# A change to a kernel

A Trainium2 kernel in raw Bass. Each change is traced through the code before it is run; then its result is given, and at the end why.

## The inputs

From the reference program:

~~~python
D_MODEL = 1024
BATCH = 1
SEQ = 1024
DEPTH = 1
N_MEM = 256
Q_BLOCK = 128
RMS_EPS = 1e-6
NEG_INF = -1e30
ROPE_THETA = 10000.0
POS_OFFSET_MAX = 1024
DIFF_HEADS = 8
DIFF_HALF_DIM = 32
DIFF_V_DIM = 2 * DIFF_HALF_DIM
DIFF_QK_WIDTH = DIFF_HEADS * 2 * DIFF_HALF_DIM
DIFF_WIDTH = DIFF_HEADS * DIFF_V_DIM
MLA_HEADS = 8
MLA_Q_RANK = 256
MLA_KV_RANK = 128
MLA_NOPE_DIM = 64
MLA_ROPE_DIM = 32
MLA_QK_DIM = MLA_NOPE_DIM + MLA_ROPE_DIM
MLA_V_DIM = 64
MLA_WIDTH = MLA_HEADS * MLA_V_DIM
MIX_WIDTH = DIFF_WIDTH + MLA_WIDTH
IN_SPLITS = (DIFF_QK_WIDTH,
             2 * DIFF_QK_WIDTH,
             2 * DIFF_QK_WIDTH + DIFF_WIDTH,
             2 * DIFF_QK_WIDTH + DIFF_WIDTH + MLA_Q_RANK,
             2 * DIFF_QK_WIDTH + DIFF_WIDTH + MLA_Q_RANK + MLA_KV_RANK)
IN_PROJ_WIDTH = IN_SPLITS[-1] + MLA_ROPE_DIM
MEM_HEADS = 4
MEM_HEAD_DIM = 128
MEM_WIDTH = MEM_HEADS * MEM_HEAD_DIM
N_GROUPS = 4
EXPERTS_PER_GROUP = 8
N_EXPERTS = N_GROUPS * EXPERTS_PER_GROUP
def setup_inputs(seed=0):
    out = dict(first_inputs(seed))
    for name, value in second_inputs(seed + 1).items():
        if name != "x":
            out[name + "_2"] = value
    return out
def setup_inputs(seed=0):
    import zlib
    import numpy as np
    out = dict(_drawn_inputs(seed))
    spreads = {}
    factors = {'diff_lambda_k2': 7.369,
     'norm_cross_g': 5.804,
     'norm_mem_g': 4.333,
     'b_group_router': 11.488,
     'b_expert_router': 3.342,
     'fox_q_gain_2': 7.179,
     'fox_k_gain_2': 8.0,
     'mlstm_i_bias_2': 200.0,
     'mlstm_h_gain_2': 4.057,
     'swa_q_gain_2': 8.0,
     'swa_k_gain_2': 8.0,
     'swa_sinks_2': 200.0,
     'rel_bias_2': 3.206}
    for name, (base, spread) in spreads.items():
        noise = np.random.default_rng([zlib.crc32(name.encode()), seed]).standard_normal(out[name].shape)
        drawn = base * np.exp(spread * noise) if base else spread * noise
        out[name] = jnp.asarray(drawn.astype(out[name].dtype))
    for name, factor in factors.items():
        out[name] = (out[name] * factor).astype(out[name].dtype)
    return out
~~~

## The kernel

This version passes the check below. Parts that the changes do not touch are left out, as marked.

~~~python
from contextlib import ExitStack
import numpy as np
import concourse.bass as bass
from concourse import mybir
F32 = mybir.dt.float32
F32R = mybir.dt.float32r
I32 = mybir.dt.int32
U32 = mybir.dt.uint32
ALU = mybir.AluOpType
ACT = mybir.ActivationFunctionType
AX = mybir.AxisListType.X
P = 128
S = 1024
D = 1024
ST = S // P
# ... lines 16 to 41 left out
HD = 64
# ... lines 43 to 205 left out
    steps(0, per_round, before=False, own=True)
# ... lines 207 to 210 left out
def norm_turn(k, phase, X, tiles, gain, HT, rows_out=None, rows_gain=None, save=None):
    nc = k.nc
    pairs = tiles // 2
    with k.phase() as ctx:
        junk = [k.sb(f"{phase}_junk{b}", [P, D], ctx=ctx) for b in range(2)]
        scaled = [k.sb(f"{phase}_scaled{b}", [P, D], ctx=ctx) for b in range(2)]
# ... lines 217 to 228 left out
        def _(act):
# ... lines 230 to 239 left out
            def scale_rows(i, b, t):
# ... lines 241 to 243 left out
                nc.scalar.activation(scaled[b][:], row_of(X, t), ACT.Copy,
# ... lines 245 to 295 left out
        if rows_out is not None:
# ... lines 297 to 299 left out
            def _(pool):
                pool.sem_inc(rows_made, 2)
                pool.wait_ge(row_gain_in, 16)
                with pool.Fori(0, pairs) as i:
                    for b in range(2):
                        pool.wait_ge(scaled_ready, 2 * i + b + 1)
                        pool.wait_ge(kept[b], 16 * i + 16)
                        nc.gpsimd.tensor_tensor(gained[b][:].rearrange(by_chunk, c=KD), scaled[b][:].rearrange(in_order, c=KD),
# ... lines 308 to 318 left out
        def _(pe):
            pe.sem_inc(turns, 2)
            with pe.Fori(0, pairs) as i:
                for b in range(2):
# ... lines 323 to 325 left out
                    for c in range(KD):
                        last = nc.tensor.transpose(turned[b][:, c, :], scaled[b][:, c * P:(c + 1) * P], k.ident[:])
# ... lines 328 to 330 left out
def project_rows(k, phase, w, n_chunks, src, kc, dest, scale=1.0, gain=None, tokens=S, low=None, column_scale=None):
    nc = k.nc
    to_dram = not isinstance(dest, tuple)
    with k.phase() as ctx:
# ... lines 335 to 376 left out
        def _(pe):
# ... lines 378 to 380 left out
            def multiply(j, b, r, sum_last):
                pe.wait_ge(*((split, 2 * j + 2 + 4) if paired else (w_in[b], 16 * r + 16)))
                pe.wait_ge(evacuated, j + 1)
                for c in range(kc):
                    if c == 2 and sum_last:
                        sum_squares(j - 1)
                    for at in range(0, tokens, HALF):
                        to = min(at + HALF, tokens)
                        last = add_product(nc, acc[b][:, at:to], part(weights[b], slice(None), c, slice(None)),
                                           part(src, slice(None), c, slice(at, to)), c == 0, c == kc - 1)
                last.then_inc(products, 1)
# ... lines 392 to 398 left out
            if gain is None:
                chunks(pe, lambda j, b, r: multiply(j, b, r, False))
            else:
                multiply(0, 0, 0, False)
                multiply(1, 1, 0, True)
                chunks(pe, lambda j, b, r: multiply(j, b, r, True), start=1)
# ... lines 405 to 658 left out
def first_tokens(k, H, vd):
    nc = k.nc
    RING = 7
    with k.phase() as ctx:
# ... lines 663 to 667 left out
        scaled = [k.sb(f"ft_scaled{b}", [P, D], ctx=ctx) for b in range(2)]
# ... lines 669 to 745 left out
        def _(pe):
            def turn_rows(t):
# ... lines 748 to 750 left out
                for c in range(KD):
                    last = nc.tensor.transpose(turned[t % 2][:, c, :], scaled[t % 2][:, c * P:(c + 1) * P], k.ident[:])
# ... lines 753 to 790 left out
        def _(act):
# ... lines 792 to 802 left out
            def scale_rows(t):
# ... lines 804 to 806 left out
                nc.scalar.activation(scaled[t % 2][:], k.X[:, t, :], ACT.Copy, scale=k.rstd[:, t:t + 1]).then_inc(scales, 1)
# ... lines 808 to 902 left out
def first_rows(k, H, vm, heads):
    nc = k.nc
    N, N_LATENT, KPE, FIRST_DIFF, HEADS_BEHIND = 12, 3, 3, 4, 5
    scale = MLA_QK ** -0.5
    with k.phase() as ctx:
# ... lines 908 to 930 left out
        (w_in0, w_in1, lams_in, latents_in, highs, lows, products, squared, sums, meaned, rooted, latent_made, kpe_made, kpe_stored,
         stage_highs, stage_lows, stored0, stored1, low_stored, head_products, nopes, q_made, q_stored0, q_stored1, values,
         consts_made, cols_turned, dots, lam_exp, angle_made, vm_products) = k.sems(
            "fr", "w_in0 w_in1 lams_in latents_in highs lows products squared sums meaned rooted latent_made kpe_made kpe_stored "
            "stage_highs stage_lows stored0 stored1 low_stored head_products nopes q_made q_stored0 q_stored1 values "
# ... lines 936 to 943 left out
        def left(j):
            return (squared, j + 1) if j < N_LATENT else (kpe_made, 3) if j == KPE else (
                (stage_lows, j - FIRST_DIFF + 1) if j < N else (values, 2 * (j - N) + 2))
# ... lines 947 to 1131 left out
        def _(dve):
# ... lines 1133 to 1193 left out
            def value_rows(u):
                dve.wait_ge(vm_products, u + 1)
                for n in range(2):
                    v.tensor_copy(vm[:, 2 * u + n, :], acc[u % 2][:, n * HALF:(n + 1) * HALF]).then_inc(values, 1)
# ... lines 1198 to 1244 left out
def twin_attention(k, heads, vd, vm, mix):
    nc = k.nc
    N = DIFF_HEADS * ST
    with k.phase() as ctx:
# ... lines 1249 to 1261 left out
        products, shifted, diff_exps, latent_exps, weighed, mixed, turns, copied, values, inverted, scaled, first_highs, first_lows, latent_highs, latent_lows = k.sems(
            "twin", "products shifted diff_exps latent_exps weighed mixed turns copied values inverted scaled first_highs first_lows latent_highs latent_lows")
# ... lines 1264 to 1297 left out
        def _(pe):
# ... lines 1299 to 1324 left out
            def multiply(kind, n):
                h, t = n // ST, tile_of(kind, n)
                out, V = (diff_out, vd) if kind == "diff" else (latent_out, vm)
                if n % ST == 0 and h:
                    pe.wait_ge(scaled, 2 * (h - 1) + (2 if kind == "diff" else 1))
                for p in pieces_of(kind, n):
                    _, _, start, end = pieces[p]
                    pe.wait_ge(copied, p + 1)
                    for c in range(start, end):
                        last = nc.tensor.matmul(out[:, t, :], turned_sb[p % 4][:, c - start, :],
                                                V[:, c, h * HD:(h + 1) * HD], start=(c == 0), stop=(c == t))
                    last.then_inc(values, 1)
            for n in range(N + 3):
                if n < N:
                    score(n, 0)
                if n >= 3:
                    multiply("diff", n - 3)
                if n < N:
                    score(n, 1)
                if 2 <= n <= N + 1:
                    turn_probs("diff", n - 2)
                    multiply("latent", n - 2)
# ... lines 1347 to 1351 left out
        def _(dve):
# ... lines 1353 to 1383 left out
            def scale_head(h, kind):
                m, out, col = (0, diff_out, 0) if kind == "diff" else (2, latent_out, DIFF_W)
                which = 0 if kind == "diff" else 1
                dve.wait_ge(values, last_piece[kind, h * ST + ST - 1] + 1)
                if h:
                    dve.wait_ge(scaled, 2 * (h - 1) + 2 - which)
                nc.vector.reciprocal(inverse[:, which, :], sums[:, m, h % 2, :]).then_inc(inverted, 1)
                dve.wait_ge(inverted, 2 * h + 2 - which)
                nc.vector.tensor_tensor(mix[:, :, col + h * HD:col + (h + 1) * HD], out[:, :, :],
                                        inverse[:, which, :].rearrange("p (t o) -> p t o", o=1).broadcast_to([P, ST, HD]),
                                        ALU.mult).then_inc(scaled, 1)
# ... lines 1395 to 1398 left out
            for n in range(N + 3):
                if n < N:
                    shift(n, 0)
                if n % ST == 2 and n > ST:
                    scale_head(n // ST - 1, "latent")
                    scale_head(n // ST - 1, "diff")
# ... lines 1405 to 1411 left out
        def _(act):
# ... lines 1413 to 1422 left out
            def copy_turned(kind, n):
                for p in pieces_of(kind, n):
                    _, _, start, end = pieces[p]
                    act.wait_ge(turns, p + 1)
                    if p >= 4:
                        act.wait_ge(values, p - 3)
# ... lines 1429 to 1446 left out
def mixed_queries(k, qt, mem_t, W, memory, w, factor, gain):
# ... lines 1448 to 1450 left out
    with k.phase() as ctx:
# ... lines 1452 to 1462 left out
        scaled = k.sb("mix_scaled", [P, D], ctx=ctx)
        raw = [*(qt[:, n, :] for n in range(4)), scaled[:]]
# ... lines 1465 to 1496 left out
        def _(pe):
# ... lines 1498 to 1515 left out
            def turn_out(t):
                pe.wait_ge(scaled_out, t + 1)
                pe.wait_ge(lows_out, t)
                for c in range(KD):
                    last = nc.tensor.transpose(turned_out[:, c, :], scaled[:, c * P:(c + 1) * P], k.ident[:])
# ... lines 1521 to 1560 left out
        def _(act):
# ... lines 1562 to 1589 left out
            def norm_out(t):
# ... lines 1591 to 1600 left out
                nc.scalar.activation(scaled[:], k.X[:, t, :], ACT.Copy, scale=k.rstd[:, t:t + 1]).then_inc(scaled_out, 1)
# ... lines 1602 to 1668 left out
        def _(dve):
# ... lines 1670 to 1729 left out
            def memory_means():
# ... lines 1731 to 1733 left out
                nc.vector.tensor_tensor_reduce(out=scaled[:], in0=mem[:, 1, :],
# ... lines 1735 to 1801 left out
def memory_tiles(k, qt, mem_t, gained, memory, logits):
# ... lines 1803 to 1805 left out
    with k.phase() as ctx:
# ... lines 1807 to 1819 left out
        scaled = [k.sb(f"cross_scaled{n}", [P, D], ctx=ctx) for n in range(2)]
# ... lines 1821 to 1828 left out
        (k_products, k_copied, v_products, v_copied, w_highs, w_lows, router_in, row_gain_in, scored, maxed, shifted, exps, summed, weighed,
         p_turns, p_copied, values, head_highs, head_lows, products, added, squares, means, roots, rstds, scaled_rows, turns,
         normed_cols, routed, routed_out, rows_made, kept0) = k.sems(
            "cross", "k_products k_copied v_products v_copied w_highs w_lows router_in row_gain_in scored maxed shifted exps summed weighed "
            "p_turns p_copied values head_highs head_lows products added squares means roots rstds scaled_rows turns "
# ... lines 1834 to 1863 left out
        def _(pool):
            pool.wait_ge(row_gain_in, 16)
            pool.wait_ge(v_products, 1)
            for t in range(ST):
# ... lines 1868 to 1870 left out
                nc.gpsimd.tensor_tensor(by_chunk(gained[:, t % 2, :]), in_order(scaled[t % 2][:]), in_order(row_gain[:]),
                                        ALU.mult).then_inc(rows_made, 1)
        @block.tensor
        def _(pe):
# ... lines 1875 to 1903 left out
            def multiply(t):
                pe.wait_ge(p_copied, t + 1)
                pe.wait_ge(v_copied, 1)
                for h in range(MEM_HEADS):
                    for c in range(2):
                        last = nc.tensor.matmul(head_cols[:, h, :], vm[:, c, h * MEM_HD:(h + 1) * MEM_HD],
                                                pt[:, 2 * h + c, :], start=(c == 0), stop=(c == 1))
                last.then_inc(values, 1)
# ... lines 1912 to 1923 left out
            def turn_rows(t):
                pe.wait_ge(scaled_rows, t + 1)
                pe.wait_ge(normed_cols, t)
                for c in range(KD):
                    last = nc.tensor.transpose(turned[:, c, :], scaled[t % 2][:, c * P:(c + 1) * P], k.ident[:])
# ... lines 1929 to 1940 left out
            for i in range(1, ST + 3):
# ... lines 1942 to 1947 left out
                if 1 <= i <= ST:
                    multiply(i - 1)
# ... lines 1950 to 1954 left out
        def _(act):
# ... lines 1956 to 1962 left out
            def copy_probs(t):
                act.wait_ge(p_turns, t + 1)
                act.wait_ge(values, t)
# ... lines 1966 to 1969 left out
            def head_high(t):
                act.wait_ge(values, t + 1)
# ... lines 1972 to 1976 left out
            def scale_rows(t):
# ... lines 1978 to 1981 left out
                nc.scalar.activation(scaled[t % 2][:], k.X[:, t, :], ACT.Copy, scale=k.rstd[:, t:t + 1]).then_inc(scaled_rows, 1)
# ... lines 1983 to 2276 left out
    N = len(SEQUENCE)
# ... lines 2278 to 2528 left out
def mixer_ahead(k):
    with ExitStack() as ahead:
# ... lines 2531 to 2533 left out
        sb("fox_y", [P, 2, S])
# ... lines 2535 to 2557 left out
def mixer_rows(k, HT, vm, biases, sinks, spare, raw, first_lower):
# ... lines 2559 to 2562 left out
    chunks = [("gates", None, None, 0)]
# ... lines 2564 to 2567 left out
    N = len(chunks)
# ... lines 2569 to 2573 left out
    with k.phase() as ctx:
# ... lines 2575 to 2784 left out
        def _(act):
# ... lines 2786 to 2790 left out
            def leave(j):
                kind, _, _, m = chunks[j]
                act.wait_ge(products, j + 1)
                if kind == "gates":
# ... lines 2795 to 2952 left out
def swiglu_up(k, hidden, HT, w_next, early, up_first, ready):
# ... lines 2954 to 2956 left out
    with k.phase() as ctx:
# ... lines 2958 to 3107 left out
        def _(dve):
# ... lines 3109 to 3113 left out
            def add_up():
                dve.wait_ge(k.up_weights_in, 32)
                nc.vector.tensor_tensor(sums[0][:, :, :], block_of(0, 2), block_of(0, 3), ALU.add).then_inc(w_sums, 1)
# ... lines 3117 to 3187 left out
            add_up()
# ... lines 3189 to 3226 left out
def gated_attention(k, HT, v2, vm, biases, sinks, fox_y, ml_y, swa_y, first_gates, lower):
    nc = k.nc
    HEADS, N = 4, SLOTS
# ... lines 3230 to 3232 left out
    with k.phase() as ctx:
# ... lines 3234 to 3258 left out
        (head_in0, head_in1, row_in0, row_in1, mo_in, conv_in, conv_stored, highs, lows, gate_products,
         evacuated, products, turns, copied, values, shifted, exps, masked, made, scaled, sunk, squared, meaned,
         rooted, normed, y_turns, y_copied, y_gained, conv_made) = k.sems(
            "ga", "head_in0 head_in1 row_in0 row_in1 mo_in conv_in conv_stored highs lows gate_products "
            "evacuated products turns copied values shifted exps masked made scaled sunk squared meaned "
# ... lines 3264 to 3269 left out
        rows_a = k.X[:, 0:2, :].rearrange("p a (t n) -> p (a t) n", n=4 * HD)
# ... lines 3271 to 3283 left out
        def kind_of(n):
            return "fox" if n < 4 * ST else "lstm" if n < 8 * ST else "window"
# ... lines 3286 to 3293 left out
        def first(n):
            return max(n % ST - 1, 0) if kind_of(n) == "window" else 0
# ... lines 3296 to 3308 left out
        BURSTS = N + 3
        bounds = [N_GATE * PART * i // BURSTS for i in range(BURSTS + 1)]
        ends = [max(i for i in range(BURSTS) if bounds[i] <= q * PART + PART - 1) - 1 for q in range(N_GATE)]
# ... lines 3312 to 3323 left out
        made_blocks = [y.rearrange("p a (b n) -> p (a b) n", n=HALF) for y in (swa_y[:, 2:4, :], fox_y[:, :, :])]
# ... lines 3325 to 3328 left out
            for at in (0, PART // 2):
                swap_parts.append((n, slice(c.start + at, c.start + at + PART // 2), tokens))
                if n < 2:
                    made_parts.append(made_blocks[n][:, at:at + PART // 2, :])
        swap_of = {S2_T2: 2, S1_T1: 4, A22_T4: 6, S3_T3: 8}
        def quarter(m, a):
            n, chunks = place[a]
            if m % 2 and a in (A11, A22):
                return raw_odd[:, n, :, :]
            return raw[:, n, chunks, :] if m else first_gates[n][:, chunks, :]
        def quarter_in(m, a):
            if m == 0:
                return k.first_gate_in, 32
            if a in (A12, A21):
                return quarters_in[a], 16 * m
            return (quarters_in[a + 4 if a == A11 else a + 2], 16 * (m // 2 + 1)) if m % 2 else (quarters_in[a], 16 * (m // 2))
        def rows_of(m, n):
            j = m % PAIRS + n * PAIRS
            return j % 4 * D + j // 4 * P
        def sums_of(m, count):
            return 2 * m + count if m < PAIRS else 2 * PAIRS + 3 * (m - PAIRS) + count
        def adds_of(m, count):
            return 3 * m + count if m < PAIRS else 3 * PAIRS + 4 * (m - PAIRS) + count
        def first_of(m):
            return 4 * m if m < PAIRS else TURN + 3 * (m - PAIRS)
        def tile_for(m, i):
            return {S2_T2: 2, A12_B21: 3, S3_T3: 3, A22_T4: 2}.get(i, m % 2)
        def stored_before(m, i):
            p = m % PAIRS
            if i in (A11_B11, S1_T1, S4_B22):
                return 16 * (p // 2 + (PAIRS // 2 if m >= PAIRS else 0))
            return 16 * (p + (PAIRS if m >= PAIRS else 0))
        def evacuation(q):
            m, i = gate_order[q]
# ... lines 3363 to 3369 stand in the diff
        y_at = {group[5]: i for i, group in enumerate(y_groups)}
        def y_evacuated(i):
            kinds = [group[0] for group in y_groups[0:i + 1]]
            gained = kinds.count("lstm")
            return (y_gained, gained) if kinds[-1] == "lstm" else (y_copied, i + 1 - gained)
        conv_load = {66: 0, 77: 1}
        conv_step = {72 + 10 * c + i: (c, i) for c in range(2) for i in range(5)}
        conv_u, conv_out, conv_b = (swa_y[:, c, :] for c in (1, 2, 3))
        row_load = (31, 33, 40, 48)
        END = N + 5
        @block.sync
        def _(sp):
            def load_head(g):
                h, b = g % 4 if g < 8 else g - 8, g % 2
                if g >= 2:
                    sp.wait_ge(products, ST * (g - 1))
                if g == 8:
                    sp.wait_ge(exps, 7 * ST)
                if g == 12:
                    sp.wait_ge(values, 8 * ST)
                own, other, other_low, own_again = own_of(g), other_of(g), other_low_of(g), own_again_of(g)
                if g < 4:
                    highs_of, lows_of, own_at, other_at = k.scratch["fox_qk"], k.scratch["fox_qk_low"], h * HD, 256 + h * HD
                elif g < 8:
                    highs_of, lows_of = plain[C_MQ - C_CU:, :], k.scratch["lstm_qk_low"]
                    own_at, other_at = (HEADS + h) * HD, h * HD
                else:
                    highs_of, lows_of, own_at, other_at = k.scratch["swa_qk"], k.scratch["swa_qk_low"], h * HD, 512 + h // 4 * HD
                sources = [(own[0:HD, :], highs_of[own_at:own_at + HD, :]), (own[HD:2 * HD, :], lows_of[own_at:own_at + HD, :])]
                if g < 8 or g % 4 == 0:
                    sources += [(other[0:HD, :], highs_of[other_at:other_at + HD, :]),
                                (other[HD:2 * HD, :], highs_of[other_at:other_at + HD, :]),
                                (other_low[0:HD, :], lows_of[other_at:other_at + HD, :]),
                                (other_low[HD:HD + 4, :], k.scratch["fox_k"][h * 4:h * 4 + 4, :] if g < 4 else k.scratch["zero_rows"])]
# ... lines 3404 to 3408 left out
            def load_branch(c):
                sp.wait_ge(values, 8 * ST)
# ... lines 3411 to 3413 left out
            def load_row(h):
                if h == 0:
                    sp.wait_ge(shifted, 4 * ST)
                elif h == 1:
                    sp.wait_ge(values, 4 * ST)
# ... lines 3419 to 3433 left out
            def gates_place(m, i):
                n, tokens = out_place[i]
                at = rows_of(m, n)
                return k.scratch["gates"][at:at + P, tokens]
# ... lines 3438 to 3468 left out
            def load_conv(c):
                if c == 0:
                    sp.wait_ge(values, 8 * ST)
# ... lines 3472 to 3535 left out
        def _(pe):
            def score(n):
                g, t = n // ST, n % ST
                pe.wait_ge(*head_target(g))
                if n:
                    pe.wait_ge(shifted, n)
                width, key = (S - t * P, t * P) if kind_of(n) == "lstm" else (chunks_of(n) * P, first(n) * P)
                own, other, other_low, own_again = own_of(g), other_of(g), other_low_of(g), own_again_of(g)
                for at in range(0, width, HALF):
                    to = min(at + HALF, width)
                    nc.tensor.matmul(scores[:, at:to], own[:, t * P:(t + 1) * P], other[:, key + at:key + to],
                                     start=True, stop=False)
                    last = nc.tensor.matmul(scores[:, at:to], own_again[0:HD + 4, t * P:(t + 1) * P],
                                            other_low[0:HD + 4, key + at:key + to], start=False, stop=True)
                last.then_inc(products, 1)
            def turn_probs(n):
                pe.wait_ge(exps, n + 1)
                pe.wait_ge(copied, turned_count(n))
                if n == 8 * ST:
                    pe.wait_ge(scaled, 8)
                for c in range(chunks_of(n)):
                    last = nc.tensor.transpose(turned[:, c, :], probs[n % 2][:, c * P:(c + 1) * P], k.ident[:])
                last.then_inc(turns, 1)
            def multiply(n):
                g, t = n // ST, n % ST
                pe.wait_ge(copied, turned_count(n) + 1)
                if t == 0 and g:
                    pe.wait_ge(scaled, g)
                col = g * HD if g < 4 else 4 * HD + (g - 8) // 4 * HD
                for c in range(chunks_of(n)):
                    last = nc.tensor.matmul(head_out[:, t, :], pt[:, c, :], v2[:, first(n) + c, col:col + HD],
                                            start=(c == 0), stop=(c == chunks_of(n) - 1))
                last.then_inc(values, 1)
            def add_up(n):
# ... lines 3570 to 3576 stand in the diff
                                            start=(c == 0), stop=(c == t))
                last.then_inc(values, 1)
            def lstm_out(t):
                return turned[:, t // 4 * 4:t // 4 * 4 + 4, :].rearrange("p c n -> p (c n)")[
                    :, t % 4 * (HD + 1):(t % 4 + 1) * (HD + 1)]
            def turn_rows(i):
                kind, rows, _, c, q, _, ready = y_groups[i]
                pe.wait_ge(normed if kind == "lstm" else scaled, ready)
                if i:
                    pe.wait_ge(*y_evacuated(i - 1))
                for t in range(4):
                    last = nc.tensor.transpose(y_turned[:, t, :], rows[:, 4 * q + t, c % 2 * P:(c % 2 + 1) * P], k.ident[:])
                last.then_inc(y_turns, 1)
            def gates(burst):
                for x in range(bounds[burst], bounds[burst + 1]):
                    q, c = x // PART, x % PART
                    m, i = gate_order[q]
                    chunks, tokens = block_of[i]
                    if c == 0:
                        pe.wait_ge(lows, q + 1)
                        if q >= 2:
                            pe.wait_ge(*evacuation(q - 2))
                        if m in (0, PAIRS) and i in swap_of:
                            pe.wait_ge(k.block_lows, swap_of[i])
                        if m == PAIRS and i == S4_B22:
                            pe.wait_ge(k.blocks_in[2], 32)
                    last = add_product(nc, gate_ps[q % 2][:], part(weights[q % RING], slice(None), c, slice(None)),
                                       part(part(HT, slice(None), chunks, tokens), slice(None), c, slice(None)), c == 0, c == PART - 1)
                    if c == PART - 1:
                        last.then_inc(gate_products, 1)
            gates(0)
# ... lines 3608 to 3622 stand in the diff
        def _(act):
            def high_part(q):
                m, i = gate_order[q]
                if i in (A11_B11, A12_B21, A22_T4):
                    act.wait_ge(*quarter_in(m, weight_of[i]))
                else:
                    act.wait_ge(sums_made, sums_of(m, {S2_T2: 2, S1_T1: 1, S3_T3: 1, S4_B22: 3}[i]))
                if q >= RING:
                    act.wait_ge(gate_products, q - RING + 1)
                nc.scalar.activation(weights[q % RING][0][:], quarter(m, weight_of[i]), ACT.Copy).then_inc(highs, 1)
            def swap_high(part_index):
                n, c, tokens = swap_parts[part_index]
                if n >= 2:
                    act.wait_ge(k.blocks_in[n - 2], 16)
                source = made_parts[part_index] if n < 2 else HT[1][:, c, tokens].bitcast(F32)
                nc.scalar.activation(HT[0][:, c, tokens], source, ACT.Copy).then_inc(k.block_highs, 1)
            def leave(q):
                m, i = gate_order[q]
                if i != A11_B11:
                    return
                t = tile_for(m, i)
                act.wait_ge(gate_products, q + 1)
                if stored_before(m, i):
                    act.wait_ge(out[t], stored_before(m, i))
                nc.scalar.activation(stage[t][:], gate_ps[q % 2][:], ACT.Copy).then_inc(evacuated, 1)
            def copy_turned(n):
                act.wait_ge(turns, turned_count(n) + 1)
                act.wait_ge(values, n)
                nc.scalar.activation(pt[:, 0:chunks_of(n), :], turned[:, 0:chunks_of(n), :], ACT.Copy).then_inc(copied, 1)
            def exponentials(n):
                g, t = n // ST, n % ST
                act.wait_ge(shifted, n + 1)
                p = probs[n % 2][:, 0:chunks_of(n) * P]
                nc.scalar.activation(p, p, ACT.Exp, scale=-1.0, bias=least[:, g % 2, t:t + 1],
# ... lines 3657 to 3668 left out
            def square(h):
                act.wait_ge(scaled, 4 + h + 1)
# ... lines 3671 to 3678 left out
            def leave_rows(i):
                _, _, y, c, q, _, _ = y_groups[i]
# ... lines 3681 to 3687 left out
            for s in range(END + 1):
                if s - 1 in y_at and y_groups[y_at[s - 1]][0] != "lstm":
                    leave_rows(y_at[s - 1])
                if 1 <= s <= N and kind_of(s - 1) != "lstm":
                    copy_turned(s - 1)
                if s < N and kind_of(s) != "lstm":
# ... lines 3694 to 3696 left out
                if s + 1 < N and kind_of(s + 1) == "lstm":
# ... lines 3698 to 3711 left out
        def _(dve):
# ... lines 3713 to 3734 left out
                    dve.wait_ge(k.partials_in[2], 16 * (m - PAIRS + 1))
                if i == S3_T3:
                    dve.wait_ge(k.partials_in[m % 2], 16 * ((m - PAIRS) // 2 + 1))
                if i in (S1_T1, S3_T3, S4_B22):
                    dve.wait_ge(added, evacuation(q - 1)[1])
                prior = {A12_B21: own, S2_T2: own, S3_T3: own, S1_T1: stage[2]}.get(i, stage[t])
                nc.vector.tensor_tensor(stage[t][:], prior[:], bank[:], ALU.add).then_inc(added, 1)
                if i == S3_T3:
                    nc.vector.tensor_tensor(stage[2][:], stage[2][:], bank[:], ALU.add).then_inc(added, 1)
            def shift(n):
                g, t = n // ST, n % ST
                width = chunks_of(n) * P
                dve.wait_ge(products, n + 1)
                if n >= 2:
                    dve.wait_ge(turns, turned_count(n - 2) + (kind_of(n - 2) != "lstm"))
                    dve.wait_ge(shifted, n - 1)
                if kind_of(n) == "fox":
                    bias, bound = causal[:, S - width:S], 3e38
                else:
                    bias, bound = biases[:, g - 8, 2 * P - width:2 * P], neg_sinks[:, g - 8:g - 7]
                    if t == 0 and g >= 10:
                        dve.wait_ge(sunk, g - 9)
                nc.vector.tensor_tensor_reduce(out=probs[n % 2][:, 0:width], in0=scores[:, 0:width], in1=bias, scale=-1.0,
                                               scalar=bound, op0=ALU.add, op1=ALU.min,
                                               accum_out=least[:, g % 2, t:t + 1]).then_inc(shifted, 1)
            def mask(n):
                g, t = n // ST, n % ST
                if t == 0:
                    dve.wait_ge(row_in[g % 2], 16 * ((g - 4) // 2 + 1))
                dve.wait_ge(turns, turned_count(n - 2) + (kind_of(n - 2) != "lstm"))
                dve.wait_ge(shifted, n - 1)
                nc.vector.tensor_tensor(probs[n % 2][:, 0:P], row[g % 2][:, t * P:(t + 1) * P], before_mask[:],
                                        ALU.add).then_inc(masked, 1)
            def weigh(n):
# ... lines 3769 to 3775 stand in the diff
            def scale_head(g):
                dve.wait_ge(values, (g + 1) * ST)
                dve.wait_ge(exps, (g + 1) * ST)
                total = sums[:, g % 2, :]
                if g >= 8:
                    dve.wait_ge(sunk, g - 7)
                    link(nc.vector.tensor_tensor(total, total, sink_exp[:, g % 2, :], ALU.add))
                link(nc.vector.reciprocal(inverse[:, g % 2, :], total))
                rows = rows_a if g < 12 else rows_b
                if g == 8:
                    dve.wait_ge(y_turns, 4)
                if g == 12:
                    dve.wait_ge(y_turns, 8)
                nc.vector.tensor_tensor(rows[:, :, g % 4 * HD:(g % 4 + 1) * HD], head_out[:, :, :],
                                        inverse[:, g % 2, :].rearrange("p (t o) -> p t o", o=1).broadcast_to([P, ST, HD]),
                                        ALU.mult).then_inc(scaled, 1)
            def divide(g):
                h = g - 4
                dve.wait_ge(values, (g + 1) * ST)
                halves = [turned[:, 4 * a:4 * a + 4, :].rearrange("p c n -> p (c n)")[:, 0:4 * (HD + 1)].rearrange(
                    "p (t n) -> p t n", n=HD + 1) for a in range(2)]
                for a in range(2):
                    last = nc.vector.tensor_copy(stats[:, 4 * a:4 * a + 4, 0:1], halves[a][:, :, HD:HD + 1])
                link(last)
                link(nc.vector.scalar_tensor_tensor(out=stats[:, :, 1:2], in0=stats[:, :, 0:1], scalar=-1.0,
                                                    in1=k.floor_col[:, :, h:h + 1], op0=ALU.mult, op1=ALU.max))
                link(nc.vector.tensor_tensor(stats[:, :, 0:1], stats[:, :, 0:1], stats[:, :, 1:2], ALU.max))
                link(nc.vector.reciprocal(stats[:, :, 1:2], stats[:, :, 0:1]))
                for a in range(2):
                    last = nc.vector.tensor_tensor(rows_b[:, 4 * a:4 * a + 4, h * HD:(h + 1) * HD], halves[a][:, :, 0:HD],
                                                   stats[:, 4 * a:4 * a + 4, 1:2].broadcast_to([P, 4, HD]), ALU.mult)
                last.then_inc(scaled, 1)
            def mean_square(h):
                dve.wait_ge(squared, h + 1)
# ... lines 3810 to 3812 left out
                nc.vector.tensor_scalar(mean[:], mean[:], 1.0 / HD, EPS, ALU.mult, ALU.add).then_inc(meaned, 1)
            def normalise(h):
                dve.wait_ge(rooted, 2 * h + 2)
                target = rows_b[:, :, h * HD:(h + 1) * HD]
                nc.vector.tensor_tensor(target, target, norm[:].rearrange("p (t o) -> p t o", o=1).broadcast_to([P, ST, HD]),
                                        ALU.mult).then_inc(normed, 1)
            def gain_rows(i):
                _, _, _, c, q, _, _ = y_groups[i]
                dve.wait_ge(y_turns, i + 1)
                dve.wait_ge(mo_in, 16)
                target = ml_y[:, c, q * HALF:(q + 1) * HALF]
                nc.vector.scalar_tensor_tensor(out=target, in0=y_turned[:, :, :].rearrange("p t n -> p (t n)"),
                                               scalar=k.gain("mlstm_h_gain_2", c, 1), in1=target,
                                               op0=ALU.mult, op1=ALU.mult).then_inc(y_gained, 1)
            def convolve(c, step):
                taps = [k.gain("conv_w_2", n * 2 + c, 1) for n in range(3)]
                if step == 0:
                    dve.wait_ge(conv_in, 48 * (c + 1))
                    link(nc.vector.tensor_tensor(conv_u, conv_u, conv_out, ALU.mult))
                elif step == 1:
                    link(nc.vector.tensor_scalar(conv_out, conv_u, taps[2], None, ALU.mult))
                elif step < 4:
                    back = step - 1
                    link(nc.vector.scalar_tensor_tensor(out=conv_out[:, back:], in0=conv_u[:, 0:S - back], scalar=taps[2 - back],
                                                        in1=conv_out[:, back:], op0=ALU.mult, op1=ALU.add))
                else:
                    nc.vector.tensor_tensor(conv_out, conv_out, conv_b, ALU.mult).then_inc(conv_made, 1)
            link(nc.vector.tensor_scalar(neg_sinks[:], sinks[:], -1.0, None, ALU.mult))
            low_part(0)
            low_part(1)
            dve.wait_ge(made, 4)
            for s in range(END + 1):
                if s < N and kind_of(s) != "lstm":
                    shift(s)
                if s + 1 < N and kind_of(s + 1) == "lstm":
# ... lines 3848 to 3859 stand in the diff
                    if s == (4 + h + 1) * ST + 5:
                        normalise(h)
                if s - 1 in y_at and y_groups[y_at[s - 1]][0] == "lstm":
                    gain_rows(y_at[s - 1])
                if s in conv_step:
                    convolve(*conv_step[s])
                if s in evac_at:
                    leave(evac_at[s])
                if s in split_at:
                    low_part(split_at[s])
                if s in swap_at:
                    for part_index in swap_at[s]:
                        swap_low(part_index)
        k.chains["dve"].settle()
def merge_branches(k, branches, merged, HT, w_next, next_raw, first_raw):
    nc = k.nc
    RING, NB = 6, len(branches)
    with k.phase() as ctx:
        y_pair = [part(HT, slice(None), b, slice(None)) for b in range(4)] + [part(pair(k, f"mb_y{b}", [P, S], ctx), slice(None)) for b in range(4, RING)]
        w_pair = [part(HT, slice(None), 4 + b, slice(None)) for b in range(4)] + [part(pair(k, f"mb_w{b}", [P, D], ctx), slice(None)) for b in range(4, RING)]
        spare = k.sb("mb_spare", [P, KD, S], ctx=ctx)
        gated_part = k.sb("mb_part", [P, S], ctx=ctx)
        raw = [spare[:, b, :] for b in range(4)]
        gate = [spare[:, 4 + b, :] for b in range(4)]
        out_ps = [k.ps(f"mb_out{b}", [P, S], ctx) for b in range(4)]
        (w_in0, w_in1, w_in2, w_in3, gate_in0, gate_in1, gate_in2, gate_in3, y_in, w_highs, w_lows, y_highs, y_lows,
         products, gates, gated, totals, next_in) = k.sems(
            "mb", "w_in0 w_in1 w_in2 w_in3 gate_in0 gate_in1 gate_in2 gate_in3 y_in w_highs w_lows y_highs y_lows "
            "products gates gated totals next_in")
        w_in, gate_in = (w_in0, w_in1, w_in2, w_in3), (gate_in0, gate_in1, gate_in2, gate_in3)
        block = ctx.enter_context(nc.Block())
        chunks = [(n, c) for n, branch in enumerate(branches) for c in range(branch[2])]
        first_chunk = [sum(branch[2] for branch in branches[0:n]) for n in range(NB)]
        last_step = [KD * (n + 1) - 1 for n, _ in chunks]
        split_before = {q: g for q, g in zip(range(2, len(chunks)), (1, 3, 5, 7, 9, 11, 17, 19))}
        gates_view = k.scratch["gates"]
# ... lines 3896 to 3946 left out
        def _(act):
# ... lines 3948 to 3963 left out
            for g in range(KD * NB):
                act.wait_ge(gate_in[g % 4], 16 * (g // 4 + 1))
                nc.scalar.activation(gate[g % 4], gate[g % 4], ACT.Sigmoid).then_inc(gates, 1)
# ... lines 3967 to 3970 left out
        def _(dve):
# ... lines 3972 to 3980 left out
            for g in range(KD * NB):
                n, i = g // KD, g % KD
                dve.wait_ge(products, g + 1)
                dve.wait_ge(gates, g + 1)
# ... lines 3985 to 3995 left out
def mixer_tokens(k, slots, weights, HT, v2, vm, x_rows, spare, ahead, next_raw):
    nc = k.nc
    W = 5 * P
    with k.phase() as ctx:
# ... lines 4000 to 4004 left out
        scaled = [spare[1][:, b, :] for b in range(2)]
# ... lines 4006 to 4051 left out
        def _(pe):
            def turn_rows(t):
# ... lines 4054 to 4056 left out
                for c in range(KD):
                    last = nc.tensor.transpose(turned[t % 2][:, c, :], scaled[t % 2][:, c * P:(c + 1) * P], k.ident[:])
# ... lines 4059 to 4090 left out
        def _(act):
# ... lines 4092 to 4094 left out
            def square(t, n):
# ... lines 4096 to 4100 left out
                nc.scalar.activation(scaled[t % 2], grown_rows if n else k.X[:, t, :], ACT.Square,
# ... lines 4102 to 4105 left out
            def scale_rows(t):
# ... lines 4107 to 4109 left out
                nc.scalar.activation(scaled[t % 2], grown_rows, ACT.Copy, scale=rstd[:, 1, t:t + 1]).then_inc(scales, 1)
# ... lines 4111 to 4229 left out
def merged_residual(k, merged, w, x_rows, gain, H, spare, up_first):
    nc = k.nc
    PART = 4
    with k.phase() as ctx:
# ... lines 4234 to 4236 left out
        junk, scaled = spare[4], spare[5:7]
# ... lines 4238 to 4277 left out
        def _(pe):
            def turn_out(t):
                pe.wait_ge(scales, t + 1)
                pe.wait_ge(gained, t)
                for c in range(KD):
                    last = nc.tensor.transpose(turned[:, c, :], scaled[t % 2][:, c * P:(c + 1) * P], k.ident[:])
# ... lines 4284 to 4305 left out
        def _(act):
# ... lines 4307 to 4319 left out
            def scale_rows(t):
# ... lines 4321 to 4325 left out
                nc.scalar.activation(scaled[t % 2], x_tile[t % 3], ACT.Copy, scale=k.rstd[:, t:t + 1]).then_inc(scales, 1)
# ... lines 4327 to 4410 left out
def second_mixer(k, slots, weights, HT, up_first, ahead):
# ... lines 4412 to 4415 left out
    with ExitStack() as ctx:
        fox_y = k.sb("fox_y", [P, 2, S], ctx=ctx)
# ... lines 4418 to 4422 left out
        with ExitStack() as inner:
# ... lines 4424 to 4434 left out
            with ExitStack() as projecting:
                raw = [k.sb(f"pr_w{b}", [P, KD, P], ctx=projecting) for b in range(2)]
                mixer_tokens(k, slots, weights, HT, v2, vm, x_rows, (fox_y, conv_y, ml_y, swa_y), ahead, raw)
                mixer_rows(k, HT, vm, biases, sinks, (fox_y, ml_y, swa_y), raw, lower[0])
            gated_attention(k, HT, v2, vm, biases, sinks, fox_y, ml_y, swa_y, raw, lower)
        branch_raw = [vm[:, :, :, :].rearrange("p t h n -> p (t h n)")[:, c * D:(c + 1) * D] for c in range(2)]
        spare = [y[:, c, :] for y, chunks in ((fox_y, 2), (ml_y, 2), (swa_y, 4)) for c in range(chunks)]
        w_merge = k.dram["w_merge_out_2"][0]
        merge_branches(k, [("w_fox_out_2", fox_y, 2, 0), ("w_mlstm_out_2", ml_y, 2, 2), ("w_swa_out_2", swa_y, 4, 3),
# ... lines 4444 to 4472 left out
    N = 7 * C
# ... lines 4474 to 4676 left out
def program(nc, dram, out):
    with ExitStack() as ctx:
        scratch = {name: nc.dram_tensor(f"scratch_{name}", shape, F32, kind="Internal").ap() for name, shape in (
# ... lines 4680 to 4684 left out
            ("x_rows", (S, D)), ("gates", (4 * D, S)), ("conv", (256, S)), ("hidden", (7 * HALF_FF * P, HALF)), ("token_blocks", (4 * P, KD // 2 * HALF)), ("debug", (1280, S)))}
# ... lines 4686 to 4713 left out
~~~

## The check

Each version is built for the chip and then run in the instruction-level simulator with its race detector on. The run must end, and the outputs must be finite and agree with the reference within bounds. A version can fail by a data race, a semaphore race, a deadlock, NaN or inf, wrong values, a read of memory that it has not written, or a refusal by the build. The simulator fills memory that was never written with NaN and refuses most reads of bytes that still belong to an earlier tile. The race detector takes semaphore waits and drains, with what follows from them, as order. Queue order serves between TensorE's matmuls and transposes, except in the row-tile case below; on another engine it does not order a compute instruction's write after an earlier compute instruction's read, whatever the distance. It also counts as data races, when nothing orders them, two engines on one PSUM bank and 32-partition quadrant, reads included; two matmuls from different row tiles of one tiling mode into one bank and quadrant; and two Pool instructions in which different Q7 cores both read or both write the same 16 partitions, the cores being counted from each operand's start partition. A wait on an engine's compute instruction covers its earlier compute instructions. Most reads of SBUF or PSUM bytes last written under another tensor's name are refused, padding included.

## Change 1, to the kernel above

~~~diff
--- before.py
+++ after.py
@@ -3363,7 +3363,7 @@
             if i == A11_B11:
                 return evacuated, m + 1
             return added, adds_of(m, q - first_of(m)) if m < PAIRS else adds_of(m, {A22_T4: 1, S3_T3: 3, S4_B22: 4}[i])
-        y_groups = [("fox", rows_a, fox_y, c, q, 35 + 2 * c + q, 1 + 2 * c) for c in range(2) for q in range(2)]
+        y_groups = [("fox", rows_a, fox_y, c, q, 35 + 2 * c + q, 2 + 2 * c) for c in range(2) for q in range(2)]
         y_groups += [("lstm", rows_b, ml_y, c, q, 71 + 2 * c + q, 4) for c in range(2) for q in range(2)]
         y_groups += [("window", (rows_a, rows_b)[c // 2], swa_y, c, q, 64 + 16 * (c + 1) + 2 + q, 8 + 2 * c + 2)
                      for c in range(4) for q in range(2)]
@@ -3570,7 +3570,8 @@
                 g, t = n // ST, n % ST
                 pe.wait_ge(shifted, n + 1)
                 if t == 0:
-                    pe.wait_ge(scaled, g)
+                    if g > 4:
+                        pe.wait_ge(scaled, g)
                     pe.wait_ge(copied, 4 * ST)
                 for c in range(t + 1):
                     last = nc.tensor.matmul(lstm_out(t), w[c][:, (t - c) * P:(t - c + 1) * P], vm[:, c, g - 4, :],
@@ -3608,15 +3609,14 @@
             for s in range(END):
                 if s < N:
                     score(s)
+                if s + 1 < BURSTS:
+                    gates(s + 1)
                 if 1 <= s <= N and kind_of(s - 1) != "lstm":
                     turn_probs(s - 1)
-                if s + 1 < BURSTS:
-                    gates(s + 1)
-                if 1 <= s <= N:
-                    if kind_of(s - 1) == "lstm":
-                        add_up(s - 1)
-                    else:
-                        multiply(s - 1)
+                if 2 <= s <= N + 1 and kind_of(s - 2) != "lstm":
+                    multiply(s - 2)
+                if 1 <= s <= N and kind_of(s - 1) == "lstm":
+                    add_up(s - 1)
                 if s in y_at:
                     turn_rows(y_at[s])
         @block.scalar
@@ -3769,7 +3769,8 @@
                 g, t = n // ST, n % ST
                 dve.wait_ge(products, n + 1)
                 dve.wait_ge(exps, n + 1)
-                dve.wait_ge(values, g * ST)
+                if g > 4:
+                    dve.wait_ge(values, g * ST)
                 width = S - t * P
                 nc.vector.scalar_tensor_tensor(out=w[t], in0=scores[:, 0:width], scalar=HD ** -0.5, in1=probs[n % 2][:, 0:width],
                                                op0=ALU.mult, op1=ALU.mult).then_inc(shifted, 1)
@@ -3848,12 +3849,10 @@
                     mask(s + 1)
                 if s < N and kind_of(s) == "lstm":
                     weigh(s)
-                if s % ST == 1 and s > ST:
-                    g = s // ST - 1
-                    if 4 <= g < 8:
-                        divide(g)
-                    else:
-                        scale_head(g)
+                if s % ST == 1 and 4 * ST < s - ST < 8 * ST:
+                    divide(s // ST - 1)
+                if s % ST == 2 and s > ST and not 4 * ST < s - ST < 8 * ST:
+                    scale_head(s // ST - 1)
                 for h in range(4):
                     if s == (4 + h + 1) * ST + 3:
                         mean_square(h)
~~~

### Trace

1. The hunks, in order.
   - `y_groups` for fox: the `scaled` threshold goes from 1, 3 to 2, 4.
   - `add_up`: `pe.wait_ge(scaled, g)` no longer runs for g = 4.
   - PE loop: `gates(s + 1)` moves ahead of `turn_probs(s - 1)`, and `multiply` runs one step later, on n = s - 2. `add_up` stays at s - 1.
   - `weigh`: `dve.wait_ge(values, g * ST)` no longer runs for g = 4.
   - DVE loop: `divide` stays at s % 8 == 1, and `scale_head` moves to s % 8 == 2.
   - The buffers involved include `turned`, `pt`, `head_out`, `w`, `rows_a`, `rows_b` and `gate_ps`. No shape changes.

2. Loop ranges, with ST = 8 and heads fox 0-3, lstm 4-7, window 8-15, so N = 128 and END = 133.
   - `divide` needs 32 < s - 8 < 64 with s % 8 == 1. That gives s = 41, 49, 57, 65 and g = 4, 5, 6, 7.
   - `scale_head` runs at s = 10, 18, 26, 34 (g = 0..3). It skips 42, 50, 58, 66, then runs at 74, ..., 130 (g = 8..15).
   - Every head is met once, in order, so `scaled` still counts heads. DVE runs to s = 133, so 130 is reached.
   - The last `multiply(127)` is at s = 129, inside `range(END)`.

3. Is `pt` still safe with the later multiply? `copy_turned(n)` waits `values` >= n, hence `multiply(n-1)`. `multiply(n)` waits `copied` at its own count plus one.
   - At PE step 5, `turn_probs(4)` waits for the copy of tile 3. That copy waits `values` 3, so `multiply(2)`, issued at step 4.
   - `multiply(3)` then follows. There is no cycle, and the single `turned` and `pt` stay ordered.

4. Does the head change close? `multiply(8)` is at PE step 10 and waits `scaled` 1.
   - `scale_head(0)` at DVE step 10 waits `values` 8, so `multiply(7)` at PE step 9.
   - Before it in DVE step 10, `shift(10)` needs `score(10)`, which starts PE step 10, and `turn_probs(8)` from step 9. All of these precede the waiting multiply.
   - The window case matches: `multiply(72)` at 74 waits `scaled` 9, made at DVE 74 from `multiply(71)` at PE 73.

5. Fox to lstm. At PE step 33 there is no turn, then `multiply(31)`, then `add_up(32)`, so `values` still rises in tile order (32, 33).
   - With the old `scaled` 4 wait, `add_up(32)` would stand before `score(34)`, while `scale_head(3)` at DVE 34 follows `weigh(34)`, which needs `products` 35. That would be a cycle, so removing the wait is required.
   - Does the removal expose a write? `add_up` writes `lstm_out`, which lies in `turned`, not `head_out`. `pe.wait_ge(copied, 4 * ST)` remains and covers the last ACT read of `turned`.
   - `head_out` is next written by `multiply(64)`, after `scaled` 8.

6. The removed wait in `weigh(32)`: `values` 32 would need `multiply(31)` at PE 33, after `score(33)`, which needs `shifted` 33 from `weigh(32)` itself. It too had to go.
   - For g > 4 the wait protects `w[t]` from the preceding head's `add_up`. For g = 4 no `add_up` has read `w`.
   - The allocation of `w` is left out, so whether it shares bytes with something fox reads cannot be settled. No printed line shows such sharing.

7. Are the transposes of fox rows ordered? The columns of chunk c are heads 2c and 2c+1, so `scaled` must be 2 for c = 0 and 4 for c = 1.
   - The old 3 leaned on the `scaled` 4 wait in `add_up(32)`; the old 1 was already covered by the `scaled` 2 wait in `multiply(16)`. The new threshold 4 replaces it exactly.
   - The c = 1 groups are at PE 37 and 38, while `scale_head(3)` is at DVE 34 and needs only PE steps up to 34. The write of `rows_a` at g = 8 still waits `y_turns` 4.

8. Return to window tiles. PE step 64 holds `add_up(63)`. Step 65 holds `turn_probs(64)`, which waits `scaled` 8, hence `divide(7)` at DVE 65.
   - That needs `values` 64 and, before it, `shift(65)` with `score(65)` and 32 turns. All are already issued.
   - `multiply(64)` comes at step 66.
   - The last y groups are at PE 130 and 131 with `scaled` 16. `scale_head(15)` at DVE 130 needs `values` 128 from PE 129.

9. Can `gates(s + 1)` ahead of `turn_probs(s - 1)` hang? It waits `lows` and `evacuation(q - 2)`, and for some products of m = 0 and m = `PAIRS` also `k.block_lows` or `k.blocks_in[2]`.
   - ACT step s holds `copy_turned(s - 1)`, which needs that transpose. At s = 31 and 32, `mask(s + 1)` on DVE needs it too. A gate wait on ACT step s (or DVE at 31 and 32) would therefore be a cycle.
   - `ends[q]` is the burst holding the last chunk minus one, which is the PE step that issues it. If evacuation stands at that step e, product q + 2 begins at step e + 1 or later.
   - ACT step e needs `turn_probs(e - 1)` and `multiply(e - 2)`, both of PE step e. That closes without a cycle.
   - The lines forming `evac_at` and `split_at` are left out. The exact step is not printed.

10. Statistics and banks. `sums[:, g % 2]` is rewritten two heads later, by exponentials that wait on a shift after `scale_head`, so one step of delay does no harm.
    - `scale_head(3)` reads `head_out` while PE writes `turned`. The printed shapes fit separate banks: scores 2, turned 2, head_out 1, y_turned 1 and gate_ps 2 make eight.
    - The Trainium skill's collision rule on PSUM goes by bank and quadrant, so these do not meet.
    - SP's `load_row(1)` still waits `values` 32, reached at PE 33, ahead of `mask(40)` at DVE 39.

11. No printed line yields a fault. The removed waits are the ones the new order would turn into cycles, and the fox thresholds restore the order they carried. The riskiest new access is the PE read of `rows_a` in `turn_rows`, closed by `pe.wait_ge(normed if kind == "lstm" else scaled, ready)` with 2 and 4. What remains is a hang through the unseen gate schedule, or sharing by `w`. The forecast is a pass.

Verdict before the run: it passes the check (chance of passing: 83 in 100).

### Result

The version passed the check. It also gave the right result on a Trainium2 chip.

## Why change 1 passed

A near version deadlocked:

~~~text
DeadlockException: Deadlock detected!
simulate(): machine quiescent with 19 timeline(s) still parked — deadlock:
  Core 0: DVE waits for ACT, ACT waits for DVE.
  Core 0: DVE is stuck at I-22883 (TensorScalarPtr, kernel.
~~~

From that version to this one:

~~~diff
--- before.py
+++ after.py
@@ -3770,5 +3770,6 @@
                 dve.wait_ge(products, n + 1)
                 dve.wait_ge(exps, n + 1)
-                dve.wait_ge(values, g * ST)
+                if g > 4:
+                    dve.wait_ge(values, g * ST)
                 width = S - t * P
                 nc.vector.scalar_tensor_tensor(out=w[t], in0=scores[:, 0:width], scalar=HD ** -0.5, in1=probs[n % 2][:, 0:width],
~~~

The easiest place to break is the fox-to-lstm boundary, because `multiply` now runs one PE step later than before. `multiply(31)` moves from PE step 32 to step 33, after `score(33)`. `score(33)` waits `shifted` 33, and that increment comes from `weigh(32)`.

The near version still runs `dve.wait_ge(values, g * ST)` for g = 4, so `weigh(32)` needs `values` 32, which `multiply(31)` makes. The cycle is `weigh(32)`, `multiply(31)`, `score(33)`, `weigh(32)`. The line `if g > 4:` breaks it. In the kernel before change 1, `multiply(31)` stood in PE step 32, where `score(32)` needs only `shifted` 32.

The two versions differ only in that wait. The message has DVE parked at a `TensorScalarPtr`, likely the `scalar_tensor_tensor` of `weigh(32)`. It names DVE and ACT, while the printed cycle runs through PE. On ACT, `copy_turned(31)` needs only `turns` 32 and `values` 31, which PE makes in step 32, ahead of `score(33)`, so the printed lines do not show why the message names that pair.

For g = 4 no earlier `add_up` has read `w`, so the wait ordered no such reuse. The rule comes from the code: a wait must not need an increment that stands behind its own result.

The trace in hindsight. The forecast was right. Step 6 decided it: it ran `values` 32, `multiply(31)`, `score(33)`, `shifted` 33 and `weigh(32)` as one cycle, which is the near version's fault. Step 5 did the same for the removed `scaled` 4 wait; no run of that alone is shown.



Step 9's claim that product q + 2 begins "at step e + 1 or later" rests on `N_GATE`, `PART` and the `evac_at` lines, which are not printed. Step 10's bank count is inferred from slices, since the allocations are left out. The pass settles, for the simulator, the doubts about the gate schedule and about sharing by `w`; the chip run gave the right result.

To carry over. When a producer moves one step later in an engine's loop, trace each remaining wait on its semaphore at the boundary between kinds of tile, and check that the awaited increment does not stand behind an instruction that needs the waiter's own result.
